# A change to a kernel

A Trainium2 kernel in raw Bass. Each change is traced through the code before it is run; then its result is given, and at the end why.

## The inputs

From the reference program:

~~~python
D_MODEL = 1024
BATCH = 1
SEQ = 512
DEPTH = 1
CHUNK = 64
LEFT_CHUNKS = 8
BAND = (LEFT_CHUNKS + 1) * CHUNK
ATT_HEADS = 8
ATT_HEAD_DIM = 64
ATT_WIDTH = ATT_HEADS * ATT_HEAD_DIM
MAX_REL = 128
LRU_WIDTH = D_MODEL
LRU_BLOCKS = 16
LRU_BLOCK = LRU_WIDTH // LRU_BLOCKS
CONV_WIDTH = 4
LRU_C = 8.0
D_FF = 2816
N_SUB = 3
EPS = 1e-6
PROJ_SIZES = (ATT_WIDTH, ATT_WIDTH, ATT_WIDTH, LRU_WIDTH, LRU_WIDTH, D_MODEL, D_MODEL)
PROJ_WIDTH = sum(PROJ_SIZES)
DEPTH_2 = 2
GRID_W = 64
CTX_LEN = 256
HEAD_DIM = 64
ROPE_FREQS = HEAD_DIM // 4
ROPE_THETA = 10000.0
Q_BLOCK = 128
ATTN_SCALE = HEAD_DIM ** -0.5
FOURIER_GROUP_DIM = 64
FOURIER_GROUPS = (3 * D_MODEL // 8) // FOURIER_GROUP_DIM
FOURIER_WIDTH = FOURIER_GROUPS * FOURIER_GROUP_DIM
DIFF_HEADS = D_MODEL // 256
DIFF_QK_WIDTH = DIFF_HEADS * 2 * HEAD_DIM
DIFF_V_DIM = 2 * HEAD_DIM
DIFF_V_WIDTH = DIFF_HEADS * DIFF_V_DIM
GQA_Q_HEADS = D_MODEL // 128
GQA_GROUP = 4
GQA_KV_HEADS = GQA_Q_HEADS // GQA_GROUP
N_MOD = 6
def setup_inputs(seed=0):
    out = dict(first_inputs(seed))
    for name, value in second_inputs(seed + 1).items():
        if name != "x":
            out[name + "_2"] = value
    return out
def setup_inputs(seed=0):
    import zlib
    import numpy as np
    out = dict(_drawn_inputs(seed))
    spreads = {}
    factors = {'norm_post': 3.062,
     'conv_b': 3.051,
     'lru_ba': 8.0,
     'lru_bx': 8.0,
     'b_mod_2': 2.752,
     'g_pre_mix_2': 7.346,
     'g_post_mix_2': 7.45,
     'g_pre_mlp_2': 6.726,
     'g_post_mlp_2': 7.8,
     'q_norm_2': 8.0,
     'k_norm_2': 8.0,
     'diff_lambda_2': 3.195,
     'diff_subln_2': 8.0,
     'conv_dw_bias_2': 8.0,
     'conv_ln_g_2': 8.0,
     'conv_ln_b_2': 25.245}
    for name, (base, spread) in spreads.items():
        noise = np.random.default_rng([zlib.crc32(name.encode()), seed]).standard_normal(out[name].shape)
        drawn = base * np.exp(spread * noise) if base else spread * noise
        out[name] = __import__('jax').numpy.asarray(drawn.astype(out[name].dtype))
    for name, factor in factors.items():
        out[name] = (out[name] * factor).astype(out[name].dtype)
    return out
~~~

## The kernel

This version passes the check below. Parts that the changes do not touch are left out, as marked.

~~~python
from contextlib import ExitStack, contextmanager
import math
import numpy as np
import concourse.bass as bass
from concourse import mybir
F32 = mybir.dt.float32
F32R = mybir.dt.float32r
ACT = mybir.ActivationFunctionType
ALU = mybir.AluOpType
AX = mybir.AxisListType
P = 128
D = 1024
# ... lines 13 to 74 left out
    ps = cols_panels(w, 0, 1024) + cols_panels(w, 1664, 2176) + merge(4480, v["w_br_diff_2"][l])
# ... lines 76 to 83 left out
def rope_tables():
# ... lines 85 to 87 left out
    cos = np.concatenate([np.cos(a) for a in ang for _ in range(2)])
# ... lines 89 to 118 left out
    def at(self, kind, key, plus=0):
        if self.known is None:
            return self.sem(kind), 1
        sem_kind, v = self.known[(kind, key)]
        out = v + plus
        assert not isinstance(out, int) or out > 0, (kind, key, plus)
        return self.sem(sem_kind), out
    @contextmanager
    def loop(self, eng, n):
        before = dict(self.count)
# ... lines 129 to 136 left out
PAR = {n: sum(m for _, m in PAR_SIZES[:i]) for i, (n, _) in enumerate(PAR_SIZES)}
NPAR = sum(m for _, m in PAR_SIZES)
CST_SIZES = [("ident", 128), ("block", 128), ("dft64", 256)]
CST = {n: sum(m for _, m in CST_SIZES[:i]) for i, (n, _) in enumerate(CST_SIZES)}
NCST = sum(m for _, m in CST_SIZES)
N_FFN = 3 * (FF1 // CW)
N_MLP = 2 * (FF2 // CW)
class Mlp:
    def __init__(self, name, gated, T, first, mod0, mods):
        self.name, self.gated, self.T, self.p0, self.mod0 = name, gated, T, first, mod0
# ... lines 147 to 160 left out
class Rows:
# ... lines 162 to 192 left out
    def bank(self, r, j):
# ... lines 194 to 204 left out
def program(nc, ctx, io, C, first, n_panels, stop):
    sem, up, at, known = C.sem, C.up, C.at, C.known
# ... lines 207 to 302 left out
    ps = ctx.enter_context(nc.psum_tensor("ps", [P, 8, 512], F32))
    y = y_whole[:, :].rearrange("p (k t) -> p k t", t=TT)
    yt = y_whole[:, :].rearrange("p (t d) -> p t d", d=D)
    def const(name):
        return cst[:, CST[name]:CST[name] + dict(CST_SIZES)[name]]
# ... lines 308 to 311 left out
    def wide(bank, T):
        return ps[:, bank:bank + len(spans(T)), :].rearrange("p a n -> p (a n)")[:, 0:T]
# ... lines 314 to 319 left out
    first = {**{n: 10 ** 6 for n in ("mix1", "ffn2", "mix2", "mlp1", "mix3", "mlp2")}, **first}
    MLPS = {"ffn1": Mlp("ffn1", True, L, first["ffn1"], 8, ((2, 2), 3, 4)),
            "ffn2": Mlp("ffn2", True, L, first["ffn2"], 36, ((), 2, 5)),
            "mlp1": Mlp("mlp1", False, TT, first["mlp1"], 56, ((), 2, 7)),
            "mlp2": Mlp("mlp2", False, L, first["mlp2"], 84, ((), 0, 7))}
# ... lines 325 to 335 left out
    NORMS = {
        "n0": (None, (L, 0, 8, ("norm_pre", 0))),
        "n1": ((L, 16, 0.5, ("norm_post", 0)), (L, 24, 32, ("norm_pre", 8))),
        "n2": ((L, 40, 1.0, ("norm_post", 8)), (L, 48, 56, ("norm_pre", 16))),
        "n3": ((L, 64, 0.5, ("norm_post", 16)), (TT, l0, l0 + 8, ("g_pre_mix", 0))),
        "n4": ((TT, l0 + 16, 1.0, ("g_post_mix", 0)), (TT, l0 + 24, l0 + 32, ("g_pre_mlp", 0))),
        "n5": ((TT, l0 + 40, 1.0, ("g_post_mlp", 0)), (TT, l1, l1 + 8, ("g_pre_mix", 8))),
        "n6": ((L, l1 + 16, 1.0, ("g_post_mix", 8)), (L, l1 + 24, l1 + 32, ("g_pre_mlp", 8))),
# ... lines 344 to 346 left out
    OUT_BANK = lambda T, half, t: 4 * half + t if T <= L else (6 * half + t) % 8
    group_of = lambda t: 0 if t < L // P else 1
    JUNK_BANK = {"n0": 4, "n4": 4}
# ... lines 350 to 354 left out
    turn_banks = lambda st: [(6,), (5,), (4,)] if st == "n0" else TURN_BANKS[NORMS[st][1][0]]
    def norm_order(st):
        post, pre = NORMS[st]
        early = [t for t in TILES(pre[0] if pre else 0) if post and t >= post[0] // P]
        out = [("pre", t) for t in early]
        last = (post or pre)[0] // P
        for n in range(last + 1):
            if n < last:
                out.append(("post" if post else "pre", n))
            if post and pre and n >= 1:
# ... lines 365 to 368 left out
    def next_panel(norm):
        return first[NEXT[norm]]
    def groups(T):
        return [g for g in enumerate(GROUPS) if g[1][1] <= T]
    ORDER = ["n0", "ffn1", "n1", "mix1", "n2", "ffn2", "n3", "mix2", "n4", "mlp1", "n5", "mix3", "n6", "mlp2", "n7"][:stop]
    NEXT = {"n0": "ffn1", "n1": "mix1", "n2": "ffn2", "n3": "mix2", "n4": "mlp1", "n5": "mix3", "n6": "mlp2"}
# ... lines 375 to 377 left out
    def _(sp):
# ... lines 379 to 395 left out
    def _(pool):
# ... lines 397 to 417 left out
        for st in [s for s in ORDER if s in NORMS and NORMS[s][0]]:
# ... lines 419 to 422 left out
    def _(act):
# ... lines 424 to 438 left out
        def root(st, what, t, src):
            w = ("post", "pre").index(what)
# ... lines 441 to 445 left out
        def gate_rows(st, banks):
            for g, _ in groups(NORMS[st][0][0]):
# ... lines 448 to 451 left out
            C.name("gate_rows", st, *C.labels[("gate_row", (st, g))])
        def norm(st, finish=None):
            post, pre = NORMS[st]
            last = (post or pre)[0] // P - 1
            if post:
                act.wait_ge(*at("gate_rows", st))
            for what, t in norm_order(st):
                if what == "post":
# ... lines 460 to 469 left out
        def norm_tail(st):
            pre = NORMS[st][1]
            if pre:
# ... lines 473 to 475 left out
                for k in range(KD):
# ... lines 477 to 479 left out
                    bank = turn_banks(st)[k % len(turn_banks(st))][0]
                    for dst, kind in ((hhi[:, k, :], "h_hi"), (hf[:, k % 3, :], "hf")):
                        for g, (a, b) in groups(T):
                            act.activation(dst[:, a:b], ps[:, bank + g, 0:b - a], ACT.Identity,
# ... lines 484 to 490 left out
        def mlp(m):
# ... lines 492 to 494 left out
            def units(c, p, i=None, mods=(0, 0)):
                for n in range(2):
# ... lines 497 to 513 left out
                    elif i is not None:
# ... lines 515 to 529 left out
            gate_rows(AFTER[st], (0, 1, 2, 3))
# ... lines 531 to 546 left out
        def keep_half(st, t, half):
            act.wait_ge(*at("y_half", (st, half, t)))
            act.activation(yt[:, t, half * 512:half * 512 + 512], ps[:, OUT_BANK(NORMS[st][0][0], half, t), :], ACT.Copy)\
               .then_inc(*up("y", (st, t) if half else (st, t, "first")))
        def last_halves(st, T, p):
            split(p + 1)
            gate_rows(st, (6, 7, 6, 7))
# ... lines 554 to 558 left out
        def mix1():
            p0 = first["mix1"]
# ... lines 561 to 666 left out
            last_halves("n2", L, p)
        def mix2(st):
            X = lambda *k: (st,) + k
            l, T, p0 = LAYER[st], TOKENS[st], first[st]
# ... lines 671 to 694 left out
            def row_exp(rows, r, j):
# ... lines 696 to 700 left out
                b = rows.bank(r, j)
# ... lines 702 to 841 left out
            last_halves("n4" if l == 0 else "n6", T, panel[0])
# ... lines 843 to 847 left out
        for n, st in enumerate(ORDER):
            if st == "n0":
                norm_tail(st)
            elif st in NORMS:
                after_mix = ORDER[n - 1].startswith("mix")
                norm(st, (lambda t, st=st: keep_half(st, t, 1)) if after_mix else None)
            elif st in MLPS:
# ... lines 855 to 858 left out
    def _(dve):
# ... lines 860 to 892 left out
        def prepare(st):
            post, pre = NORMS[st]
# ... lines 895 to 901 left out
            if post:
                T, tg, factor, (gain, j) = post
                for g, _ in groups(T):
                    dve.scalar_tensor_tensor(v[:, g, :], mods[:, tg:tg + KD, g], factor,
                                             pcol(gain, j, KD), ALU.mult, ALU.mult).then_inc(*up("gate_col", (st, g)))
            if pre:
                T, _, tsc, (gain, j) = pre
                for g, _ in groups(T):
                    dve.scalar_tensor_tensor(v[:, 2 + g, :], mods[:, tsc:tsc + KD, g], 1.0,
                                             pcol(gain, j, KD), ALU.add, ALU.mult).then_inc(*up("scale_col", (st, g)))
        def norm_stats(st, finish=None):
            post, pre = NORMS[st]
            ready = 0
            order = norm_order(st)
            for what, t in order:
                if what == "post":
                    if finish:
                        while ready <= min(t + 1, post[0] // P - 1):
                            finish(ready)
                            ready += 1
                    if t == 0:
                        dve.wait_ge(*at("gate_rows", st))
                    dve.wait_ge(*at("ss", (st, "post", t)))
                    dve.tensor_tensor(yt[:, t, :], yt[:, t, :], grow[:, group_of(t), :], ALU.mult).then_inc(*up("gated_y", (st, t)))
                    dve.wait_ge(*at("root", (st, "post", t)))
# ... lines 927 to 930 left out
                else:
                    dve.wait_ge(*at("root", (st, "pre", t)))
                    chain(dve.reciprocal(stat[:, 1, t:t + 1], stat[:, 1, t:t + 1]))
                    if post and t < post[0] // P:
                        dve.wait_ge(*at("x_new", (st, t)))
                    dve.tensor_scalar(yt[:, t, :], x[:, t, :], stat[:, 1, t:t + 1], None, ALU.mult).then_inc(*up("xn", (st, t)))
        def norm_low(st):
            pre = NORMS[st][1]
# ... lines 939 to 1019 left out
        def mix1():
# ... lines 1021 to 1059 left out
            p = first["mix1"] + 8
# ... lines 1061 to 1124 left out
            for j in range(2):
                p = first["mix1"] + 14 + 7 * j
# ... lines 1127 to 1137 left out
            prepare("n2")
# ... lines 1139 to 1141 left out
        def mix2(st):
            X = lambda *k: (st,) + k
            l, T, p0 = LAYER[st], TOKENS[st], first[st]
# ... lines 1145 to 1152 left out
            def head_norm(tag, T, size, src, gain, dst, bank, out_event, before):
# ... lines 1154 to 1156 left out
                dve.tensor_scalar(rstd[:, 0:T], wide(bank, T), 1.0 / size, EPS, ALU.mult, ALU.add)\
# ... lines 1158 to 1190 left out
            def row_max(rows, r, j):
# ... lines 1192 to 1196 left out
                b = rows.bank(r, j)
# ... lines 1198 to 1255 left out
            def normed_and_turned(tag, t, bank, sum_bank, T, gain, dst):
                dve.wait_ge(*at("out", (pg if tag == "gk" else pg + 1 + t // 2, t % 2 if tag == "gq" else 0)))
                before = {("gk", 0): None, ("gq", 0): ("gk", 0)}.get((tag, t), ("gq", t - 1))
                head_norm((tag, t), T, 64, wide(bank, T), gain, dst, sum_bank, "hnormed", before)
# ... lines 1260 to 1309 left out
                for t in range(a // P, b // P):
                    dve.wait_ge(*at("fh", X(t)))
                    dve.tensor_tensor(fl[:, t % 2, :], wide(2 * (t % 2), TT), fh[:, t % 2, :].bitcast(F32), ALU.subtract)\
                       .then_inc(*up("fl", X(t)))
                    taps(1, 4 + 27 * t // (T // P), 4 + 27 * (t + 1) // (T // P))
                for f in range(3):
                    dve.wait_ge(*at("yf_hi", X(g, f)))
                    dve.tensor_tensor(cl[:, f, a:b], ps[:, 4 + f, 0:b - a], ch[:, f, a:b].bitcast(F32), ALU.subtract)\
                       .then_inc(*up("yf_lo", X(g, f)))
            for f in range(3):
                C.name("c_lo", X("f", f), *C.labels[("yf_lo", X(groups(T)[-1][0], f))])
            pm = pf + 2 + len(DFT_PANELS[l])
            taps(2, 0, 31)
            dve.wait_ge(*at("mean_sum", X(2)))
            chain(dve.tensor_scalar(cv[:, 0:T], wide(0, T), 1.0 / 384, None, ALU.mult))
            for n in range(3):
                dve.tensor_tensor(vp[:, n, 0:T], vp[:, n, 0:T], cv[:, 0:T], ALU.subtract).then_inc(*up("centred", X(n)))
            merge("f", 0, pm + 2)
            dve.wait_ge(*at("var_sum", X(2)))
            dve.tensor_scalar(rstd[:, 0:T], wide(2, T), 1.0 / 384, EPS, ALU.mult, ALU.add).then_inc(*up("cvar", X()))
            dve.wait_ge(*at("croot", X()))
            chain(dve.reciprocal(rstd[:, 0:T], rstd[:, 0:T]))
            for n in range(3):
                dve.tensor_tensor(vp[:, n, 0:T], vp[:, n, 0:T], rstd[:, 0:T], ALU.mult).then_inc(*up("cnormed", X(n)))
            merge("f", 1, pm + 2)
            keep_lo("c", 3, cl, ch, lambda k: vp[:, k, 0:T])
            merge("c", 0, pm + 8)
            merge("c", 1, pm + 8)
            prepare(AFTER[st])
            dve.wait_ge(*at("gated", X("c", 1, 3)))
            for k in range(KD):
                dve.wait_ge(*at("c_hi", X("out", k)))
                dve.tensor_tensor(ml[:, k, 0:T], y[:, k, 0:T], mh[:, k, 0:T].bitcast(F32), ALU.subtract)\
                   .then_inc(*up("c_lo", X("out", k)))
        def mix_dve(st):
            if st == "mix1":
                mix1()
            else:
                mix2(st)
        finish = None
        for st in ORDER:
            if st == "n0":
                prepare(st)
            if st in NORMS:
                if st != "n0":
                    norm_stats(st, finish)
                norm_low(st)
                finish = None
            elif st in MLPS:
                finish = mlp(MLPS[st])
            else:
                mix_dve(st)
    @block.tensor
    def _(pe):
        def tri(out, a, b, first, last):
            pe.matmul(out, a[0], b[0], start=first, stop=False)
            pe.matmul(out, a[0], b[1], start=False, stop=False)
            return pe.matmul(out, a[1], b[0], start=False, stop=last)
        def wtile(p, kt, cw, k, c0, n=P):
            s = k * cw + c0
            return whi[:, p % 2, s:s + n], wlo[:, p % 2, s:s + n]
        def mod(k, i=None, by=0):
            pe.wait_ge(mod_read, lin(k - 7, by, i))
            for n in range(2):
                for c in range(1 if k < NM1 else 2):
                    ins = pe.matmul(ps[:, 7, bass.ds(lin(4 * k + 2 * n + c, 4 * by, i), 1)],
                                    macc[:, k % macc_ring(k), c, n * P:(n + 1) * P], ones[:, 0:1], start=True, stop=True)
            ins.then_inc(mod_used, 1)
        def first_sum(k):
            pe.wait_ge(*at(f"first_read{k % 2}", k))
            for n in range(2):
                ins = pe.matmul(ps[:, 7, 4 * k + 2 * n:4 * k + 2 * n + 1], macc[:, k // 2, 0, n * P:(n + 1) * P], ones[:, 0:1],
                                start=True, stop=True)
            return ins
        def first_mod(k):
            pe.wait_ge(*at("csil", "all"))
            pe.wait_ge(*at(f"first_mod{k}", "in"))
            for n in range(2):
                for j in range(KD):
                    c = j * CW + n * P
# ... lines 1390 to 1395 stand in the diff
            if k >= KD:
                return
            if k >= len(ring):
                pe.wait_ge(*at("hf", (st, k - len(ring), groups(T)[-1][0])))
            bank = ring[k % len(ring)][0]
            if k == 0 and NORMS[st][0]:
# ... lines 1402 to 1407 stand in the diff
            ins.then_inc(*up("turned", (st, k)))
        def gate_rows(st, banks, reader=None):
            for g, _ in groups(NORMS[st][0][0]):
                pe.wait_ge(*at("gate_col", (st, g)))
                if reader:
                    claim(banks[2 * g:2 * g + 2], ("gate_row", (st, g)))
                for k in range(KD):
                    col = vec[:, int(st[1]) % 2, g, k:k + 1].to_broadcast([P, P])
                    ins = pe.matmul(ps[:, banks[2 * g + k // 4], (k % 4) * P:(k % 4 + 1) * P], col, const("ident"), start=True, stop=True)
                ins.then_inc(*up("gate_sums", (st, g)))
# ... lines 1418 to 1425 stand in the diff
                    pe.wait_ge(*at("y", (st, min(t + 1, 3))))
                    for k in range(KD):
                        ins = pe.transpose(ps[:, LAST_BANKS[t] + k // 4, (k % 4) * P:(k % 4 + 1) * P], x[:, t, k * P:(k + 1) * P], const("ident"))
                    ins.then_inc(*up("x_turned", t))
        def turn_more(st, k):
            turn_h(st, k + len(turn_banks(st)))
        def mlp(m):
            st, T, H, O = m.name, m.T, m.H, m.O
            for kind in ("up_first", "down"):
                C.start(kind, st)
            pre = ORDER[ORDER.index(st) - 1]
            def up_product(p, n, h, k):
                mv = slice(*spans(T)[0 if m.gated else h])
                return tri(ps[:, 2 * n + h, 0:mv.stop - mv.start],
                           wtile(p + n if m.gated else p, KD, CW, k, h * P if m.gated else n * P),
                           (hhi[:, k, mv], hlo[:, k, mv]), k == 0, k == KD - 1)
            def first_ups():
                pe.wait_ge(lo_ready, m.p0 + 1)
                for k in range(KD):
                    pe.wait_ge(*at("h_lo", (pre, k)))
                    for n in range(1 if m.gated else 2):
                        for h in range(2 if m.gated else H):
                            ins = up_product(m.p0, n, h, k)
                        if k == KD - 1:
                            if m.gated or n == 1:
                                ins.then_inc(panel_used, 1)
                            else:
                                ins.then_inc(*up("up_first"))
                    turn_more(pre, k)
                if m.gated:
                    pe.wait_ge(lo_ready, m.p0 + 2)
                    for h in range(2):
                        for k in range(KD):
                            ins = up_product(m.p0, 1, h, k)
                    ins.then_inc(panel_used, 1)
            def ups(c, p, i=None):
                for n in range(2):
                    pn = p + n if m.gated else p
                    if m.gated or n == 0:
                        pe.wait_ge(lo_ready, lin(pn + 1, m.per_trip, i))
                    pe.wait_ge(*at("hid", ("start", st), lin(2 * (c - 1) + n + 1, 4, i)))
                    for h in range(2 if m.gated else H):
                        for k in range(KD):
                            ins = up_product(p, n, h, k)
                    if m.gated or n == 1:
                        ins.then_inc(panel_used, 1)
                    else:
                        ins.then_inc(*up("up_first"))
            def down(c, p, i=None):
                pe.wait_ge(lo_ready, lin(p + 1, m.per_trip, i))
                pe.wait_ge(*at("hid_lo", ("start", st), lin(2 * c + 2, 4, i)))
                for o in range(O):
                    tok, half = slice(o // 2 * P, (o // 2 + 1) * P), o % 2
                    prior = O * (c + 1) + o - 3 if o >= 3 else O * c + max(q for q in range(O) if q % 3 == o)
                    pe.wait_ge(*at("added", ("start", st), lin(prior + 1, 2 * O, i)))
                    for k in range(2):
                        ins = tri(ps[:, 4 + o % 3, :], (dhi[:, c % 2, k, tok], dlo[:, c % 2, k, tok]),
                                  wtile(p, 2, D, k, half * 512, 512), k == 0, k == 1)
                    if o < O - 1:
                        ins.then_inc(*up("down"))
                    if c == m.C - 1 and o == 1:
                        gate_rows(AFTER[st], (0, 1, 2, 3))
                ins.then_inc(panel_used, 1)
            first_ups()
            def sums(mods, i=None):
                for v in range(mods[1]):
                    mod(mods[0] + v, i, 2 * m.half)
            for n in range(len(m.lead)):
                ups(1 + n, m.panel(1 + n))
                down(n, m.panel(1 + n) + m.UP)
                sums(m.lead_mods(n))
            with C.loop(pe, m.trips) as i:
                for u in range(2):
                    c = m.loop0 + u
                    ups(c, m.panel(c), i)
                    down(c - 1, m.panel(c) + m.UP, i)
                    sums(m.loop_mods(u), i)
            for c in m.rest:
                ups(c, m.panel(c))
                down(c - 1, m.panel(c) + m.UP)
# ... lines 1506 to 1518 left out
        def project(p, kt, cw, src, T, banks, events, ready=None, whole=True, more=None):
            pe.wait_ge(lo_ready, p + 1)
            if ready and len(set(banks)) == len(banks):
                for n, bank in enumerate(banks):
                    claim(range(bank, bank + len(spans(T))), events[n])
                for k in range(kt):
                    pe.wait_ge(*at(*ready(k)))
                    for n, bank in enumerate(banks):
                        for h, (a, b) in enumerate(spans(T)):
                            ins = tri(ps[:, bank + h, 0:b - a], wtile(p, kt, cw, k, n * P), src(k, a, b), k == 0, k == kt - 1)
# ... lines 1529 to 1544 left out
        def by_token(p, cw, c0, c1, T, banks, events, n0=0):
# ... lines 1546 to 1555 left out
        def out_product(st, T, p, src, ready):
            gate_rows(st, (6, 7, 6, 7), reader=True)
            for half in range(2):
                for rows in range(2):
                    q = p + 2 * half + rows
                    pe.wait_ge(lo_ready, q + 1)
                    for t in TILES(T):
                        bank = OUT_BANK(T, half, t)
                        if rows == 0:
                            claim([bank], ("y", (st, t) if half else (st, t, "first")))
                        for k in range(4):
# ... lines 1567 to 1569 left out
                            ins = tri(ps[:, bank, :], src(kk, t * P, (t + 1) * P), wtile(q, 4, 512, k, 0, 512), kk == 0, kk == KD - 1)
# ... lines 1571 to 1574 left out
        def mix1():
            p0 = first["mix1"]
# ... lines 1577 to 1610 left out
            def turn(u):
                pe.wait_ge(*at("probs", (u, 3)))
                for j in TURN_ORDER:
# ... lines 1614 to 1616 left out
                    for i in range(j, 4):
                        ins = pe.transpose(ps[:, b, c + (i - j) * P:c + (i - j + 1) * P], pr[:, u % 2, i, j * P:(j + 1) * P], const("ident"))
# ... lines 1619 to 1653 left out
            for t in range(4, 6):
# ... lines 1655 to 1658 left out
                for k in range(KD):
                    ins = pe.transpose(ps[:, b + k // 4, (k % 4) * P:(k % 4 + 1) * P], ctxin[:, k, (t - 4) * P:(t - 3) * P], const("ident"))
                ins.then_inc(*up("ctx_in", t))
            out_product("n2", L, p0 + 28, lambda k, a, b: (bhi[:, k, a:b], blo[:, k, a:b]), lambda k: ("blo", ("out", k)))
        def mix2(st):
            X = lambda *k: (st,) + k
            l, T, p = LAYER[st], TOKENS[st], first[st]
# ... lines 1666 to 1682 left out
            def head_sum(tag, T, bank, weights):
                pe.wait_ge(*at("hsq", X(tag)))
                claim(range(bank, bank + len(spans(T))), ("hms", X(tag)))
                for h, (a, b) in enumerate(spans(T)):
                    ins = pe.matmul(ps[:, bank + h, 0:b - a], weights, pr2[:, 0, 0, a:b], start=True, stop=True)
                ins.then_inc(*up("hsum", X(tag)))
            def row_scores(rows, r, j, keys):
# ... lines 1690 to 1692 left out
                b = rows.bank(r, j)
# ... lines 1694 to 1710 left out
            def attention(rows, keys, values):
                for step in rows.first_steps():
                    row_scores(rows, *step, keys)
                for r in range(len(rows)):
# ... lines 1715 to 1721 left out
                    for k in range((k1 - k0) // P):
                        ins = pe.transpose(ps[:, 4 + k // 4, (k % 4) * P:(k % 4 + 1) * P],
                                           pr2[:, r % 2, 0, k * P:(k + 1) * P], const("ident"))
# ... lines 1725 to 1744 left out
            head_sum(("gk", 0), TT, 6, const("block"))
            for a in range(2):
                project(p + 1 + a, KD, CW, from_h, T, tuple(GQ_BANK[2 * a:2 * a + 2]),
                        [("hnormed", X(("gq", 2 * a + n))) for n in range(2)])
                for n in range(2):
                    head_sum(("gq", 2 * a + n), T, 6, const("block"))
# ... lines 1751 to 1758 left out
            def layer_sums(event, bank, ready, src, reader):
                claim(range(bank, bank + len(spans(T))), reader)
                for n in range(3):
                    pe.wait_ge(*at(ready, X(n)))
                    for h, (a, b) in enumerate(spans(T)):
                        ins = pe.matmul(ps[:, bank + h, 0:b - a], ones[:, :], src(n, a, b), start=(n == 0), stop=(n == 2))
# ... lines 1765 to 1769 left out
            def over_group(t):
                b = 2 * (t % 2)
                claim([b, b + 1], ("fl", X(t)))
                for f in range(3):
                    ins = pe.matmul(ps[:, b + f // 2, (f % 2) * CW:(f % 2 + 1) * CW], uf_tile[f][:, t * P:(t + 1) * P],
                                    const("dft64"), start=True, stop=True)
# ... lines 1776 to 1808 left out
            out_product("n4" if l == 0 else "n6", T, p, lambda k, a, b: (mh[:, k, a:b], ml[:, k, a:b]), lambda k: ("c_lo", X("out", k)))
# ... lines 1810 to 1817 left out
        for t in TILES(L):
# ... lines 1819 to 1821 left out
            for k in range(KD):
                ins = pe.transpose(ps[:, b + k // 4, (k % 4) * P:(k % 4 + 1) * P], xin[:, k, t * P:(t + 1) * P], const("ident"))
# ... lines 1824 to 1832 left out
        for st in ORDER:
            if st == "n0":
                pass
            elif st in NORMS:
                norm(st)
            elif st in MLPS:
# ... lines 1839 to 1843 left out
def lay_out(v):
    v = {k: np.asarray(a) for k, a in v.items()}
    first, panels = {}, []
    def stage(name, ps):
        first[name] = len(panels)
# ... lines 1849 to 1851 left out
    ps = []
# ... lines 1853 to 1883 left out
    par = np.concatenate([par[n] for n, _ in PAR_SIZES], axis=1)
# ... lines 1885 to 1897 left out
    return {k: np.ascontiguousarray(a, dtype=np.float32) for k, a in arrays.items()}, first
def build(nc, shapes, first, stop=99, known=None):
    io = {k: nc.dram_tensor(k, shape, F32, kind="ExternalInput").ap() for k, shape in shapes.items()}
    io["outT"] = nc.dram_tensor("outT", (D, L), F32, kind="ExternalOutput").ap()
    with ExitStack() as ctx:
        C = Counts(nc, ctx, known)
        program(nc, ctx, io, C, first, shapes["panels"][0], stop)
    return C.labels
def kernel(**inputs):
    import concourse.bacc as bacc
    from concourse.bass_utils import run_bass_kernel_spmd
    arrays, first = lay_out(inputs)
    shapes = {k: a.shape for k, a in arrays.items()}
    counts = build(bacc.Bacc("TRN2", target_bir_lowering=False, num_devices=1), shapes, first)
    nc = bacc.Bacc("TRN2", target_bir_lowering=False, num_devices=1)
    build(nc, shapes, first, known=counts)
    r = run_bass_kernel_spmd(nc, [arrays], core_ids=[0])
    return np.ascontiguousarray(r.results[0]["outT"].T)[None]
~~~

## The check

Each version is built for the chip and then run in the instruction-level simulator with its race detector on. The run must end, and the outputs must be finite and agree with the reference within bounds. A version can fail by a data race, a semaphore race, a deadlock, NaN or inf, wrong values, a read of memory that it has not written, or a refusal by the build. The simulator fills memory that was never written with NaN and refuses most reads of bytes that still belong to an earlier tile.

## Change 1, to the kernel above

~~~diff
--- before.py
+++ after.py
@@ -1390,6 +1390,10 @@
                     ins = pe.matmul(ps[:, 7, 4 * k + 2 * n:4 * k + 2 * n + 1], FIRST_MODS[k][:, c:c + P], csil[:, 0, j:j + 1],
                                     start=(j == 0), stop=(j == KD - 1))
             ins.then_inc(*up(f"first_read{k % 2}", k))
+        def keep_warm(st, n):
+            bank = 6 if st == "n4" else 3
+            for _ in range(n):
+                pe.matmul(ps[:, bank, 0:P], const("ident"), const("ident"), start=True, stop=True)
         def turn_h(st, k):
             T = NORMS[st][1][0]
             ring = turn_banks(st)
@@ -1402,6 +1406,8 @@
                 pe.wait_ge(*at("y", (st, NORMS[st][0][0] // P - 1)))
             for t in TILES(T):
                 if k == 0:
+                    if NORMS[st][0] and t:
+                        keep_warm(st, 20 if t == T // P - 1 else 14)
                     pe.wait_ge(*at("xn", (st, t)))
                 c = bank * 512 + t * P
                 ins = pe.transpose(ps[:, c // 512, c % 512:c % 512 + P], yt[:, t, k * P:(k + 1) * P], const("ident"))
@@ -1418,8 +1424,18 @@
         def norm(st):
             post, pre = NORMS[st]
             if pre:
+                if st == "n4":
+                    pe.wait_ge(*at("y", (st, 0)))
+                elif st in ("n2", "n6"):
+                    pe.wait_ge(*at("y", (st, 3, "first")))
+                elif post:
+                    pe.wait_ge(*at("gate_rows", st))
+                if post:
+                    keep_warm(st, 16)
                 for k in range(len(turn_banks(st))):
                     turn_h(st, k)
+                if post:
+                    keep_warm(st, 8)
             else:
                 for t in TILES(L):
                     pe.wait_ge(*at("x_new", (st, t)))
~~~

### Trace

1. The diff, hunk by hunk.
 - Hunk 1 adds `keep_warm(st, n)`: n matmuls of `ident` by `ident` into `ps[:, bank, 0:P]`. The bank is 6 for n4 and 3 otherwise. There is no wait, `claim` or increment.
 - Hunk 2 runs `keep_warm` in `turn_h` when k == 0 and t >= 1, before the `xn` wait. The count is 14, or 20 for the last t.
 - Hunk 3 adds three waits in `norm` (`y(st,0)`, `y(st,3,"first")`, `gate_rows`), then 16 matmuls before the first turn and 8 after the ring has been filled.

2. Operands. `const("ident")` is an SBUF slice of `cst`, 128 columns, already used as a moving operand by `gate_rows`. The output is 128 fp32 columns in one bank, and the only writer is TensorE. This is legal. `start=True` clears the written-bits of the whole bank but leaves the data, so no open accumulation group may sit in that bank. At norm time the printed groups of the preceding stage are closed, since their last matmuls, with `stop` set, come before it in the PE's queue.

3. Waits: can any of them block for ever? `y(st, t)` is incremented by `keep_half` on ScalarE after the second half. `y(st,3,"first")` is incremented after half 0 of t = 3. `gate_rows` is named by ScalarE from its `gate_row` label. None of them needs work that the tensor queue issues after the new wait: `out_product` has issued its products and `gate_rows` its sums by then. At n4, `y(n4,0)` is the bank 6 copy, and the existing wait `y(st, last)` in `turn_h` is stronger. No cycle appears.

4. First 16 matmuls, n2 and n6. `OUT_BANK` for T = 512 is `4 * half + t`, so bank 3 holds half 0 of t = 3. Its reader is the ScalarE copy that increments `y(st,3,"first")`, and the wait covers exactly that. `gate_rows` there uses banks 6 and 7. The output reader of bank 3 is closed.

5. First 16 matmuls, n1, n3 and n5. `gate_rows(AFTER[st], (0,1,2,3))` puts group 1 into banks 2 and 3 (only n5 has it). The `gate_rows` wait follows ScalarE's read. The up products in bank 3 are read before `hid_lo`, on which the last `down` waited. Closed against those readers. Whether the norms' scratch bank reaches bank 3 cannot be settled, since the default beside `JUNK_BANK` is in lines left out.

6. First 16 matmuls, n4. T = 768, and `(6 * half + t) % 8` gives half 0 banks 0 to 5 and half 1 banks 6, 7, 0, 1, 2, 3. Bank 6 holds half 1 of t = 0, and `y(n4,0)` follows its copy. The earlier gate rows in bank 6 were claimed away before that product. The opening run is ordered.

7. Which banks does n4 turn into? `TURN_BANKS` is left out, so its use has to fix it as far as it can. `turn_h` writes column `bank * 512 + t * P` for t = 0..5, so each ring entry at 768 tokens takes a bank and the next one. ScalarE's `norm_tail` agrees, reading `ps[:, bank + g, ...]`.
 The stage after n4 is mlp1, which is not gated. Its `first_ups` runs n = 0, 1 and h over H, the halves of 768 tokens, into bank `2 * n + h`, which is banks 0 to 3. It does so while `turn_more` keeps filling the ring. A ring entry in banks 0 to 3 would be overwritten by the open sums, so the entries must lie in banks 4 to 7.

8. Which entry comes first? `JUNK_BANK` gives n4 bank 4. The lines that use it are left out, but the name and the 1024-column rows fit a ScalarE scratch output over banks 4 and 5 for the squares. At k = 0, t = 0 the PE waits only for `y(st, last)` and `xn(n4,0)`. `norm_order` interleaves post n with pre n - 1, so ScalarE is still squaring later rows then. A first entry touching 4 or 5 would collide with that scratch. This points to (6, 7) first, then (4, 5). n0 has the same form: junk at 4, ring `[(6,), (5,), (4,)]`.

9. `turn_h("n4", 0)` by hand with bank = 6.
 - t = 0: no warm run, then wait `xn(0)`, and the transpose goes into bank 6, columns 0:128.
 - t = 1: `keep_warm("n4", 14)` writes `ps[:, 6, 0:128]`, the same columns. The turned row block for tokens 0..127 becomes the identity.
 - t = 3: another 14 do the same.
 - t = 5: 20 more, then the transpose into bank 7, columns 128:256, and `turned(n4,0)` is incremented.
 These writes are all on the PE, whose matmuls complete in program order, so this part is no race. ScalarE will read finite wrong values for chunk 0.

10. The closing run. `turn_h("n4", 1)` has k = 1 < len(ring), so the wait `hf(st, k - len(ring), ...)` is skipped, and the visible `xn` wait is only for k == 0. The PE then issues `keep_warm("n4", 8)` into bank 6, columns 0:128, with no wait. Meanwhile `turned(n4,0)` has released ScalarE to read `ps[:, 6, 0:512]` for `h_hi` and `hf`. `hf(n4,0)`, the event that would tell the PE of that read, is first awaited at k = 2 in `turn_more`, after the warm run. Nothing orders the PE write against ScalarE's read. The Trainium skill's PSUM page says that a TensorE write and a ScalarE read of one bank and quadrant at once raise a collision.

11. Does the other order of the ring save it? With (4, 5) first and (6, 7) second, step 9 would be harmless, but the run of 8 would land on chunk 1's turned block in bank 6. That is after `turned(n4,1)` has released ScalarE, so the same unordered pair appears. Only a ring with no bank 6, the single entry (4, 5), escapes. That entry would sit on the scratch of step 8.

12. The other norms after the first run. n3 and n5 also turn 768 tokens. If their ring is the same, in banks 4 to 7, bank 3 stays clear of it. The 512-token ring is not printed, so bank 3 against it is left open for n1, n2 and n6.

13. Weighing. The riskiest access is `keep_warm("n4", 8)` into bank 6 while ScalarE reads the turned chunk there. No printed line closes it. The overwrite in step 9 would also spoil values, but the outputs are compared only at the end, whereas the race detector should meet the unordered pair during the run. The forecast is a data race on PSUM bank 6 at n4, with wrong values as the second possibility. The doubt that remains is the unprinted ring.

Verdict before the run: it fails with a data race (chance of passing: 11 in 100).

### Result

The version failed with a data race.

~~~text
PsumBankConflict: PSUM bank conflict (core 0): Activation READ(ps) and the earlier PE WRITE(ps) both use PSUM bank 6, partitions 0-31, and nothing orders them: the earlier instruction is PE instruction #10487 and engine Activation is only synchronized with PE instructions through #10474.
Prior Instruction I-19218 :  PE Matmult out=[dt.float32@ps_set+3072:[[4096, 128], [1, 128]]] in=[dt.float32@b_cst_set:[[512, 128], [1, 128]], dt.float32@b_cst_set:[[512, 128], [1, 128]]] start_tensor_calc=True stop_tensor_calc=True tile_size=(128, 128) tile_position=(0, 0) 
Current Instruction I-2438 : ACT Activation wait:S[sm_turned]>=33 out=[dt.float32r@b_hhi_set:[[6144, 128], [1, 512]]] in=[dt.float32@ps_set+3072:[[4096, 128], [1, 512]], dt.float32@b_mods_set+192:[[336, 128], [1, 1]], dt.float32@b_vec_set+16:[[64, 128], [1, 1]], 0] func=ActivationFunctionType.Identity  update:S[sm_h_hi]++1
~~~

## Trying a fix

Step 10 found this: `sm_turned`>=33 is turned(n4,0), after 32 earlier turns; ACT knows PE through #10474, while #10487 is of the closing run in bank 6. Warm runs after `y(n4,5)` need a bank outside the ring, bank 3; this also cures step 9's overwrite. The opening run stays in 6.

~~~diff
--- before.py
+++ after.py
@@ -1391,6 +1391,5 @@
                                     start=(j == 0), stop=(j == KD - 1))
             ins.then_inc(*up(f"first_read{k % 2}", k))
-        def keep_warm(st, n):
-            bank = 6 if st == "n4" else 3
+        def keep_warm(st, n, bank=3):
             for _ in range(n):
                 pe.matmul(ps[:, bank, 0:P], const("ident"), const("ident"), start=True, stop=True)
@@ -1432,5 +1431,5 @@
                     pe.wait_ge(*at("gate_rows", st))
                 if post:
-                    keep_warm(st, 16)
+                    keep_warm(st, 16, 6 if st == "n4" else 3)
                 for k in range(len(turn_banks(st))):
                     turn_h(st, k)
~~~

At n4 the last reader of bank 3 is the copy of half 1 of t = 5, and `turn_h` waits for `y(n4,5)` before any warm run there. The turned chunks likely lie in banks 4 to 7, and mlp1 later opens its sums in bank 3 behind the runs in queue order. The opening run in bank 6 follows `y(n4,0)`. The remaining risk is an unprinted use of bank 3 in n4, n5 or n6; n1 to n3 already passed with that bank. Chance of passing: 90 in 100.

The patched version passed the check.

The patched version passed, values included, but was not run on a chip. The patch cures both faults: the closing run and the runs in `turn_h` leave bank 6 at n4. It gives up no warm matmul and adds no wait. The forecast's "n1 to n3 already passed" says too much: the failing run only reached n4 without a report. Its "likely" banks 4 to 7 rest on left-out lines, so that nothing else live meets these runs in bank 3 rests on the pass.

## Why change 1 failed

Two engines on one PSUM bank need an order between them: the message applies this rule, and the Trainium skill's PSUM page gives it per bank and quadrant. Before the change, within a norm's turns the PE wrote a ring bank again only after `turn_h` had waited for `hf` of the chunk read there.

The second rule is that a dummy write may not land on live data, even where queue order rules out a race.

A chip would be harmed (not run): overlap raises a collision and corrupts reads, and on any schedule the runs inside `turn_h` would leave the identity in tokens 0 to 127 of chunk 0.

The trace in hindsight. Step 10 decided it. Steps 7 and 8 rested on the left-out `TURN_BANKS` and on a guess about the scratch in bank 4. The message settles part of the doubt: chunk 0 is read from bank 6, so that entry is first in the ring and step 11's other order does not arise. The second fault, in step 9, follows from the printed code once the message gives bank 6 for chunk 0, and is gone in the patched version. Step 12's doubt about the 512-token ring is answered only by the simulator's pass.

To carry over. When dummy matmuls are added to keep the PE busy, check for each call site that the columns they write hold no live data, that no accumulation group is open in their PSUM bank, and that every other engine's access to the bank in the same partitions is ordered before or after them. A wait that covers the first call need not cover later ones.
